# PE warm-up matmuls, finer layer-norm steps on the Vector engine, and the last output tiles moved from ScalarE to VectorE

A Trainium2 kernel in raw Bass, reviewed for correctness before it was run.

## The reference

~~~python
import math
import jax, jax.numpy as jnp
from jax import lax
import numpy as np
D_MODEL = 2048
BATCH = 1
SEQ = 256
DEPTH = 1
CHUNK = 64
SSD_EXPAND = 2
SSD_D_INNER = SSD_EXPAND * D_MODEL
SSD_HEAD_DIM = 64
SSD_HEADS = SSD_D_INNER // SSD_HEAD_DIM
SSD_GROUPS = 8
SSD_HEADS_PER_GROUP = SSD_HEADS // SSD_GROUPS
SSD_STATE = 128
SSD_CONV = 4
SSD_CONV_DIM = SSD_D_INNER + 2 * SSD_GROUPS * SSD_STATE
SSD_NORM_GROUP = SSD_D_INNER // SSD_GROUPS
ATT_HEAD_DIM = 64
ATT_Q_HEADS = D_MODEL // ATT_HEAD_DIM
ATT_KV_HEADS = 8
ATT_GROUP = ATT_Q_HEADS // ATT_KV_HEADS
ATT_Q_WIDTH = ATT_Q_HEADS * ATT_HEAD_DIM
ATT_KV_WIDTH = ATT_KV_HEADS * ATT_HEAD_DIM
ATT_WINDOW = 128
WINDOW_CHUNKS = ATT_WINDOW // CHUNK
ATT_SCALE = ATT_HEAD_DIM ** -0.5
FFN_HIDDEN = -(-8 * D_MODEL // (3 * 256)) * 256
DEEPNORM_ALPHA = (2 * DEPTH) ** 0.25
DEEPNORM_BETA = (8 * DEPTH) ** -0.25
LN_EPS = 1e-5
RMS_EPS = 1e-5
IN_WIDTHS = (SSD_D_INNER, SSD_CONV_DIM, SSD_HEADS, ATT_Q_WIDTH, ATT_KV_WIDTH, ATT_KV_WIDTH, D_MODEL, D_MODEL)
IN_SPLITS = tuple(int(s) for s in np.cumsum(IN_WIDTHS)[:-1])
N_IN = int(sum(IN_WIDTHS))
kernel_name = "hybrid_ssd_swa_sink_gated_deepnorm"
F32 = jnp.float32
def layer_norm(x, g, b):
    xf = x.astype(F32)
    mu = jnp.mean(xf, axis=-1, keepdims=True)
    xc = xf - mu
    var = jnp.mean(xc * xc, axis=-1, keepdims=True)
    return (xc * lax.rsqrt(var + LN_EPS) * g + b).astype(x.dtype)
def causal_depthwise_conv(u, w, bias):
    k_taps = w.shape[0]
    seq = u.shape[1]
    up = jnp.pad(u, ((0, 0), (k_taps - 1, 0), (0, 0)))
    out = bias + w[0] * up[:, 0:seq]
    for k in range(1, k_taps):
        out = out + w[k] * up[:, k:k + seq]
    return out
def shift_chunks(t, j):
    if j == 0:
        return t
    nc = t.shape[1]
    pad = [(0, 0), (j, 0)] + [(0, 0)] * (t.ndim - 2)
    return jnp.pad(t, pad)[:, :nc]
def ssd_chunked(xh, dt, a, bm, cm):
    b, seq = xh.shape[0], xh.shape[1]
    nc = seq // CHUNK
    G, R, P, N = SSD_GROUPS, SSD_HEADS_PER_GROUP, SSD_HEAD_DIM, SSD_STATE
    x = (xh * dt[..., None]).reshape(b, nc, CHUNK, G, R, P)
    da = jnp.transpose((dt * a).reshape(b, nc, CHUNK, G, R), (0, 3, 4, 1, 2))
    a_cum = jnp.cumsum(da, axis=-1)
    B = bm.reshape(b, nc, CHUNK, G, N)
    C = cm.reshape(b, nc, CHUNK, G, N)
    seg = a_cum[..., :, None] - a_cum[..., None, :]
    causal = jnp.tril(jnp.ones((CHUNK, CHUNK), dtype=bool))
    decay = jnp.exp(jnp.where(causal, seg, -jnp.inf))
    cb = jnp.einsum('bclgn,bcsgn->bgcls', C, B)
    w = cb[:, :, None] * decay
    y_diag = jnp.einsum('bgrcls,bcsgrp->bclgrp', w, x)
    decay_to_end = jnp.transpose(jnp.exp(a_cum[..., -1:] - a_cum), (0, 3, 4, 1, 2))
    states = jnp.einsum('bclgn,bclgrp->cbgrpn', B, x * decay_to_end[..., None])
    chunk_decay = jnp.moveaxis(jnp.exp(a_cum[..., -1]), -1, 0)
    def step(h, inp):
        s_c, d_c = inp
        return d_c[..., None, None] * h + s_c, h
    h0 = jnp.zeros((b, G, R, P, N), F32)
    _, prev = lax.scan(step, h0, (states, chunk_decay))
    decay_in = jnp.transpose(jnp.exp(a_cum), (0, 3, 4, 1, 2))
    y_off = jnp.einsum('bclgn,cbgrpn->bclgrp', C, prev) * decay_in[..., None]
    return (y_diag + y_off).reshape(b, seq, SSD_HEADS, P)
def sliding_window_sink_attention(q, k, v, sinks):
    b, seq = q.shape[0], q.shape[1]
    nc = seq // CHUNK
    q = q.reshape(b, nc, CHUNK, ATT_KV_HEADS, ATT_GROUP, ATT_HEAD_DIM)
    k = k.reshape(b, nc, CHUNK, ATT_KV_HEADS, ATT_HEAD_DIM)
    v = v.reshape(b, nc, CHUNK, ATT_KV_HEADS, ATT_HEAD_DIM)
    back_order = range(WINDOW_CHUNKS - 1, -1, -1)
    k_band = jnp.concatenate([shift_chunks(k, j) for j in back_order], axis=2)
    v_band = jnp.concatenate([shift_chunks(v, j) for j in back_order], axis=2)
    s = jnp.einsum('bclkgd,bcskd->bkgcls', q, k_band).astype(F32) * ATT_SCALE
    back = (WINDOW_CHUNKS - 1) - jnp.arange(WINDOW_CHUNKS * CHUNK) // CHUNK
    valid = jnp.arange(nc)[:, None] >= back[None, :]
    s = jnp.where(valid[:, None, :], s, -jnp.inf)
    sink = sinks.astype(F32).reshape(ATT_KV_HEADS, ATT_GROUP)[None, :, :, None, None, None]
    sink = jnp.broadcast_to(sink, s.shape[:-1] + (1,))
    p = jax.nn.softmax(jnp.concatenate([s, sink], axis=-1), axis=-1)[..., :-1]
    o = jnp.einsum('bkgcls,bcskd->bclkgd', p.astype(v.dtype), v_band)
    return o.reshape(b, seq, ATT_Q_WIDTH)
def token_mixer(x, w_in, conv_w, conv_b, dt_bias, a_log, d_skip, ssd_norm_w, sinks, w_pa, w_pb, w_o):
    b, seq, _ = x.shape
    proj = x @ w_in
    z, xbc, dt, q, k, v, ga, gb = jnp.split(proj, IN_SPLITS, axis=-1)
    xbc = jax.nn.silu(causal_depthwise_conv(xbc, conv_w, conv_b))
    xs, bm, cm = jnp.split(xbc, (SSD_D_INNER, SSD_D_INNER + SSD_GROUPS * SSD_STATE), axis=-1)
    dt = jax.nn.softplus(dt.astype(F32) + dt_bias.astype(F32))
    a = -jnp.exp(a_log.astype(F32))
    xh = xs.reshape(b, seq, SSD_HEADS, SSD_HEAD_DIM).astype(F32)
    y = ssd_chunked(xh, dt, a,
                    bm.reshape(b, seq, SSD_GROUPS, SSD_STATE).astype(F32),
                    cm.reshape(b, seq, SSD_GROUPS, SSD_STATE).astype(F32))
    y = y + d_skip.astype(F32)[:, None] * xh
    y = y.reshape(b, seq, SSD_D_INNER) * jax.nn.silu(z.astype(F32))
    yg = y.reshape(b, seq, SSD_GROUPS, SSD_NORM_GROUP)
    yg = yg * lax.rsqrt(jnp.mean(yg * yg, axis=-1, keepdims=True) + RMS_EPS)
    y_ssd = (yg.reshape(b, seq, SSD_D_INNER) * ssd_norm_w).astype(x.dtype)
    y_att = sliding_window_sink_attention(q, k, v, sinks)
    merged = jax.nn.sigmoid(ga) * (y_ssd @ w_pa) + jax.nn.sigmoid(gb) * (y_att @ w_pb)
    return merged @ w_o
def swiglu(x, w_gu, w_down):
    gate, up = jnp.split(x @ w_gu, 2, axis=-1)
    return (jax.nn.silu(gate) * up) @ w_down
def setup_inputs(seed: int = 0) -> dict:
    key = jax.random.key(seed)
    ks = jax.random.split(key, 24)
    def nrm(k, shape, scale):
        return jax.random.normal(k, shape, F32) * scale
    x = jax.random.normal(ks[0], (BATCH, SEQ, D_MODEL), F32)
    w_in = nrm(ks[1], (DEPTH, D_MODEL, N_IN), D_MODEL ** -0.5)
    conv_w = nrm(ks[2], (DEPTH, SSD_CONV, SSD_CONV_DIM), SSD_CONV ** -0.5)
    conv_b = nrm(ks[3], (DEPTH, SSD_CONV_DIM), 0.02)
    dt0 = jnp.exp(jax.random.uniform(ks[4], (DEPTH, SSD_HEADS), F32, math.log(1e-3), math.log(1e-1)))
    dt_bias = dt0 + jnp.log(-jnp.expm1(-dt0))
    a_log = jnp.log(jax.random.uniform(ks[5], (DEPTH, SSD_HEADS), F32, 1.0, 16.0))
    d_skip = 1.0 + nrm(ks[6], (DEPTH, SSD_HEADS), 0.02)
    ssd_norm_w = 1.0 + nrm(ks[7], (DEPTH, SSD_D_INNER), 0.02)
    sinks = nrm(ks[8], (DEPTH, ATT_Q_HEADS), 1.0)
    w_pa = nrm(ks[9], (DEPTH, SSD_D_INNER, D_MODEL), SSD_D_INNER ** -0.5)
    w_pb = nrm(ks[10], (DEPTH, ATT_Q_WIDTH, D_MODEL), ATT_Q_WIDTH ** -0.5)
    w_o = nrm(ks[11], (DEPTH, D_MODEL, D_MODEL), DEEPNORM_BETA * D_MODEL ** -0.5)
    ln1_g = 1.0 + nrm(ks[12], (DEPTH, D_MODEL), 0.02)
    ln1_b = nrm(ks[13], (DEPTH, D_MODEL), 0.02)
    w_gu = nrm(ks[14], (DEPTH, D_MODEL, 2 * FFN_HIDDEN), D_MODEL ** -0.5)
    w_down = nrm(ks[15], (DEPTH, FFN_HIDDEN, D_MODEL), DEEPNORM_BETA * FFN_HIDDEN ** -0.5)
    ln2_g = 1.0 + nrm(ks[16], (DEPTH, D_MODEL), 0.02)
    ln2_b = nrm(ks[17], (DEPTH, D_MODEL), 0.02)
    return {"x": x, "w_in": w_in, "conv_w": conv_w, "conv_b": conv_b, "dt_bias": dt_bias,
            "a_log": a_log, "d_skip": d_skip, "ssd_norm_w": ssd_norm_w, "sinks": sinks,
            "w_pa": w_pa, "w_pb": w_pb, "w_o": w_o, "ln1_g": ln1_g, "ln1_b": ln1_b,
            "w_gu": w_gu, "w_down": w_down, "ln2_g": ln2_g, "ln2_b": ln2_b}
def reference(x, w_in, conv_w, conv_b, dt_bias, a_log, d_skip, ssd_norm_w, sinks,
              w_pa, w_pb, w_o, ln1_g, ln1_b, w_gu, w_down, ln2_g, ln2_b):
    for i in range(DEPTH):
        h = token_mixer(x, w_in[i], conv_w[i], conv_b[i], dt_bias[i], a_log[i], d_skip[i],
                        ssd_norm_w[i], sinks[i], w_pa[i], w_pb[i], w_o[i])
        x = layer_norm(DEEPNORM_ALPHA * x + h, ln1_g[i], ln1_b[i])
        x = layer_norm(DEEPNORM_ALPHA * x + swiglu(x, w_gu[i], w_down[i]), ln2_g[i], ln2_b[i])
    return x
_drawn_inputs = setup_inputs
def setup_inputs(seed=0):
    import zlib
    import numpy as np
    out = dict(_drawn_inputs(seed))
    spreads = {}
    factors = {'conv_b': 7.481,
     'd_skip': 8.0,
     'ssd_norm_w': 8.0,
     'sinks': 56.905,
     'ln1_g': 2.783,
     'ln1_b': 2.667,
     'ln2_g': 8.444,
     'ln2_b': 8.216,
     'w_pb': 2.898}
    for name, (base, spread) in spreads.items():
        noise = np.random.default_rng([zlib.crc32(name.encode()), seed]).standard_normal(out[name].shape)
        drawn = base * np.exp(spread * noise) if base else spread * noise
        out[name] = __import__('jax').numpy.asarray(drawn.astype(out[name].dtype))
    for name, factor in factors.items():
        out[name] = (out[name] * factor).astype(out[name].dtype)
    return out
~~~

## The kernel before

This version passed the check below.

Parts that the change does not touch are left out, as marked.

~~~python
from contextlib import ExitStack
import numpy as np
import concourse.bass as bass
from concourse import mybir
F32 = mybir.dt.float32
F32R = mybir.dt.float32r
ACT = mybir.ActivationFunctionType
ALU = mybir.AluOpType
AX = mybir.AxisListType
P = 128
D_MODEL = 2048
SEQ = 256
SSD_INNER = 2 * D_MODEL
SSD_HEADS = 64
SSD_GROUPS = 8
HEADS_PER_GROUP = SSD_HEADS // SSD_GROUPS
SSD_STATE = 128
SSD_HEAD_DIM = 64
CONV_TAPS = 4
CONV_DIM = SSD_INNER + 2 * SSD_GROUPS * SSD_STATE
Q_HEADS = 32
KV_HEADS = 8
ATT_HEAD_DIM = 64
ATT_CHUNK = 64
KV_WIDTH = KV_HEADS * ATT_HEAD_DIM
FFN_HIDDEN = -(-8 * D_MODEL // (3 * 256)) * 256
ALPHA = 2 ** 0.25
ATT_SCALE = ATT_HEAD_DIM ** -0.5
LN_EPS = 1e-5
RMS_EPS = 1e-5
Z_COL = 0
XS_COL = SSD_INNER
B_COL = XS_COL + SSD_INNER
C_COL = B_COL + SSD_GROUPS * SSD_STATE
DT_COL = Z_COL + SSD_INNER + CONV_DIM
Q_COL = DT_COL + SSD_HEADS
K_COL = Q_COL + Q_HEADS * ATT_HEAD_DIM
V_COL = K_COL + KV_WIDTH
GA_COL = V_COL + KV_WIDTH
GB_COL = GA_COL + D_MODEL
RING = 4
CHUNK = 1024
KT = D_MODEL // P
KT_Y = SSD_INNER // P
KT_H = FFN_HIDDEN // P
GU_PAIRS = FFN_HIDDEN // 256
Y_TILE = [12, 16, 0, 4, 8, 20, 24, 28]
C_KV, B_KV = 0, 0
C_ATT, B_ATT = 16, 4
C_DT, B_DT = C_ATT + 8 * KV_HEADS, B_ATT + 2 * KV_HEADS
C_PB, B_PB = C_DT + 2, B_DT + 1
C_SSD, B_SSD = C_PB + 32, B_PB + 8
C_PA, B_PA = C_SSD + 24 * SSD_GROUPS, B_SSD + 6 * SSD_GROUPS
C_O, B_O = C_PA + 64, B_PA + 8
C_GU, B_GU = C_O + 32, B_O + 8
C_DN, B_DN = C_GU + 8 * GU_PAIRS, B_GU + 2 * GU_PAIRS
K_ID, K_ONES, K_CUM0, K_CUM1, K_CAUSAL, K_BAND = 0, 128, 256, 384, 512, 896
K_WIDTH = 1280
GP_CONV, GP_BIAS, GP_SKIP, GP_NORM = 0, 24, 30, 34
GP_WIDTH = 38
LN_COL = SSD_GROUPS * GP_WIDTH
PAR_WIDTH = LN_COL + 4 * KT
class Count:
    def __init__(self, base, step=0, i=None):
        self.base, self.step, self.i = base, step, i
    def __add__(self, n):
        return Count(self.base + n, self.step, self.i)
    def value(self):
        return self.base if self.i is None else self.i * self.step + self.base
def at(i, base, step):
    return Count(base + step * i) if isinstance(i, int) else Count(base, step, i)
def wait(eng, sem, count):
    count = count if isinstance(count, Count) else Count(count)
    if count.i is None and count.base <= 0:
        return
    eng.wait_ge(sem, count.value())
class Chain:
# ... lines 78 to 82 left out
    def wait(self):
        if self.loop is None:
            self.eng.wait_ge(self.sem, self.total)
        else:
            i, first, per, entry = self.loop
            self.eng.wait_ge(self.sem, i * per + (self.total - first * per))
# ... lines 89 to 91 left out
    def enter(self, i, first, per):
        self.loop = (i, first, per, self.total)
    def leave(self, times):
        i, first, per, entry = self.loop
        assert self.total - entry == per, self.total - entry
# ... lines 97 to 102 left out
def hybrid_trunk(nc, x_t, w_in, heads, sinks, w_pa, w_pb, w_o, w_gu, w_down, consts, params, out_t):
    with ExitStack() as ctx:
        def sem(name):
            return ctx.enter_context(nc.semaphore(name))
        KB = 1024
# ... lines 108 to 197 left out
        ps = ctx.enter_context(nc.psum_tensor("ps", [P, 4, 2, SEQ], F32))
        pw = ctx.enter_context(nc.psum_tensor("pw", [P, 4, 512], F32))
        c_rows = nc.dram_tensor("c_rows", (SSD_GROUPS, HEADS_PER_GROUP * SEQ), F32, kind="Internal").ap()
# ... lines 201 to 221 left out
        seg_ready, decay_done = sem("seg_ready"), sem("decay_done")
        conv_done, conv_silu_done, z_silu_done = sem("conv_done"), sem("conv_silu_done"), sem("z_silu_done")
        xt_done, x_dt_ready = sem("xt_done"), sem("x_dt_ready")
        weights_ready, y_done = sem("weights_ready"), sem("y_done")
        gated, squared, square_summed = sem("gated"), sem("squared"), sem("square_summed")
        norm_summed, var_ready, sqrt_done, y_ready = sem("norm_summed"), sem("var_ready"), sem("sqrt_done"), sem("y_ready")
        y_hi_done, y_lo_done = sem("y_hi_done"), sem("y_lo_done")
        merged_ready, merged_hi_done, merged_lo_done = sem("merged_ready"), sem("merged_hi_done"), sem("merged_lo_done")
        ln_acc_ready, ln_summed, ln_shifted = sem("ln_acc_ready"), sem("ln_summed"), sem("ln_shifted")
        ln_squared, ln_sq_ready, ln_sq_summed = sem("ln_squared"), sem("ln_sq_ready"), sem("ln_sq_summed")
        ln_var_ready = sem("ln_var_ready")
        ln_sqrt_done, ln_scaled = sem("ln_sqrt_done"), sem("ln_scaled")
        x1_hi_done, x1_lo_done = sem("x1_hi_done"), sem("x1_lo_done")
        gate_silu, h_taken, h_hi_done, h_lo_done = (
            sem("gate_silu"), sem("h_taken"), sem("h_hi_done"), sem("h_lo_done"))
        out_ready, out_stored = sem("out_ready"), sem("out_stored")
        dve_step = sem("dve_step")
        block = ctx.enter_context(nc.Block())
        @block.sync
        def _(sp):
            def load(c, src):
                wait(sp, lo_split, c + (1 - RING))
                slot = c.base % RING
                n = src.shape[2]
                sp.dma_start(raw[:, slot, :].rearrange("p (k n) -> p k n", n=n), src).then_inc(raw_landed[slot], 16)
            def wide(w, kc, cols):
                return w[kc * 512:(kc + 1) * 512, cols].rearrange("(k p) n -> p k n", p=P)
            def tall(w, kc, cols):
                return w[kc * 1024:(kc + 1) * 1024, cols].rearrange("(k p) n -> p k n", p=P)
            def load_block(c, w, cols, n):
                for kc in range(n):
                    load(c + kc, wide(w, kc, cols))
            for n in range(4):
                for kc in range(4):
                    if n == 0:
                        sp.dma_start(x_raw[:, 4 * kc:4 * kc + 4, :], x_t[512 * kc:512 * kc + 512].rearrange(
                            "(k p) t -> p k t", p=P)).then_inc(x_landed[kc], 16)
                    load(Count(C_KV + 4 * n + kc), wide(w_in, kc, slice(K_COL + 256 * n, K_COL + 256 * (n + 1))))
            with sp.Fori(0, KV_HEADS) as j:
                c = at(j, C_ATT, 8)
                load_block(c, w_in, ds(j, 256, Q_COL, 256), 4)
                load_block(c + 4, w_in, ds(j, 256, GB_COL, 256), 4)
            for kc in range(2):
                load(Count(C_DT + kc), tall(w_in, kc, slice(DT_COL, DT_COL + P)))
            with sp.Fori(0, 4) as i:
                for b in range(2):
                    load_block(at(i, C_PB + 4 * b, 8), w_pb, ds(i, 512, 256 * b, 256), 4)
            with sp.Fori(0, SSD_GROUPS) as g:
                c = at(g, C_SSD, 24)
                for b in range(2):
# ... lines 272 to 278 left out
                load_block(c + 20, w_in, ds(g, 256, GA_COL, 256), 4)
            with sp.Fori(0, 4) as i:
                for b in range(2):
                    load_block(at(i, C_PA + 8 * b, 16), w_pa, ds(i, 512, 256 * b, 256), 8)
            with sp.Fori(0, 4) as i:
                for b in range(2):
                    load_block(at(i, C_O + 4 * b, 8), w_o, ds(i, 512, 256 * b, 256), 4)
            with sp.Fori(0, GU_PAIRS) as i:
                load_block(at(i, C_GU, 8), w_gu, ds(i, 256, 0, 256), 4)
                load_block(at(i, C_GU + 4, 8), w_gu, ds(i, 256, FFN_HIDDEN, 256), 4)
            with sp.Fori(0, 2) as i:
                for b in range(4):
                    load_block(at(i, C_DN + 11 * b, 44), w_down, ds(i, 1024, 256 * b, 256), 11)
            out_v = out_t.rearrange("(k p) t -> p k t", p=P)
            for n in range(4):
                sp.wait_ge(out_ready, 4 * (n + 1))
                sp.dma_start(out_v[:, 4 * n:4 * n + 4, :], res[:, 4 * n:4 * n + 4, :]).then_inc(out_stored, 16)
            sp.wait_ge(out_stored, 64)
        @block.gpsimd
        def _(pool):
            pool.dma_start(cst[:], consts).then_inc(consts_landed, 16)
            pool.dma_start(par[:], params).then_inc(consts_landed, 16)
            pool.dma_start(sink_b[:], sinks.to_broadcast([P, Q_HEADS])).then_inc(consts_landed, 16)
            pool.dma_start(hd[:], heads).then_inc(consts_landed, 16)
            pool.wait_ge(block_evacuated, B_KV + 2)
            for half in range(2):
                for odd in range(2):
                    dst = kd[64 * half:64 * half + 64].rearrange("p (a b) t -> p b a t", b=2)[:, odd]
                    pool.dma_start(dst, kv_fm[64 * odd:64 * odd + 64, 0:4, :]).then_inc(k_spread, 16)
            pool.wait_ge(cum_copied, 1)
            pool.dma_start(c_rows.rearrange("g (h t) -> (g h) t", h=HEADS_PER_GROUP), dts[0][:]).then_inc(cum_stored, 16)
            pool.wait_ge(cum_stored, 16)
            def spread_rows(g):
                pool.dma_start(c_row[:].rearrange("p h t -> p (h t)"),
                               c_rows[ds(g, 1, 0, 1), :].to_broadcast([P, HEADS_PER_GROUP * SEQ])
                               ).then_inc(c_row_landed, 16)
            spread_rows(0)
# ... lines 316 to 319 left out
        def _(pe):
            def multiply(c, b, wide, pair, kts, rhs_hi, rhs_lo, rhs_hl, first, last):
# ... lines 322 to 326 left out
                for m in pair:
                    bank = 2 * (b.base % 2) + m
                    for n, kt in enumerate(kts):
                        o = n * 256 + m * P if wide else n * P
                        start = first and n == 0
                        if rhs_hl is not None:
                            pe.matmul(ps[:, bank, :, :], w_hi[:, slot, o:o + P], rhs_hl(kt),
                                      start=start, stop=False, skip_group_check=True)
                        else:
                            pe.matmul(ps[:, bank, 0, :], w_hi[:, slot, o:o + P], rhs_hi(kt),
                                      start=start, stop=False, skip_group_check=True)
                            pe.matmul(ps[:, bank, 1, :], w_hi[:, slot, o:o + P], rhs_lo(kt),
                                      start=False, stop=False, skip_group_check=True)
                        mm = pe.matmul(ps[:, bank, 1, :], w_lo[:, slot, o:o + P], rhs_hi(kt),
                                       start=False, stop=last and n == len(kts) - 1, skip_group_check=True)
                mm.then_inc(chunk_multiplied, 1)
            def hl(buf):
                return dict(rhs_hi=lambda kt: buf[:, kt, 0, :], rhs_lo=None, rhs_hl=lambda kt: buf[:, kt, :, :])
            X, YA, M, X1, H = hl(x_hl), hl(yatt_hl), hl(merged_hl), hl(x1_hl), hl(h_hl)
            Y = dict(rhs_hi=lambda kt: y_hi[:, Y_TILE[kt // 4] + kt % 4, :], rhs_lo=lambda kt: y_lo[:, kt, :], rhs_hl=None)
            def wide(c, b, kc, n, src):
                multiply(c + kc, b, True, (0, 1), range(4 * kc, 4 * kc + 4), first=kc == 0, last=kc == n - 1, **src)
            def tall(c, b, kc, m, src):
                multiply(c + kc, b, False, (m,), range(8 * kc, 8 * kc + 8), first=kc == 0, last=kc == 1, **src)
            def turn(out, in_):
                return pe.transpose(out, in_, ident)
            for n in range(4):
                for kc in range(4):
                    if n == 0:
                        pe.wait_ge(x_lo_done, kc + 1)
                    wide(Count(C_KV + 4 * n), Count(B_KV + n), kc, 4, X)
            def att_scores(j):
                wait(pe, block_evacuated, at(j, B_ATT + 1, 2))
                wait(pe, k_picked, at(j, 1, 1))
                for h in range(4):
                    kk = kz[:, h % 2, :]
                    pe.matmul(pw[:, 0, P * h:P * h + P], q_fm[:, h // 2, 0:P], kk[:, 0:P],
                              start=True, stop=True, skip_group_check=True)
                    mm = pe.matmul(pw[:, 1 + h // 2, 256 * (h % 2):256 * (h % 2) + 256], q_fm[:, h // 2, P:2 * P], kk,
                                   start=True, stop=True, skip_group_check=True)
                mm.then_inc(scores_done, 1)
            def att_turn_probs(j):
# ... lines 369 to 372 left out
            def att_values(j):
                wait(pe, probs_copied, at(j, 1, 1))
                wait(pe, v_picked, at(j, 1, 1))
                for h in range(4):
                    o = ATT_HEAD_DIM * h
                    pe.matmul(pw[:, 3, o:o + 64], prob_t[:, 3 * h, :], v_cur[:, 0, :],
                              start=True, stop=True, skip_group_check=True)
                    pe.matmul(pw[:, 3, 256 + o:256 + o + 64], prob_t[:, 3 * h + 1, :], v_cur[:, 0, :],
                              start=True, stop=False, skip_group_check=True)
                    mm = pe.matmul(pw[:, 3, 256 + o:256 + o + 64], prob_t[:, 3 * h + 2, :], v_cur[:, 1, :],
                                   start=False, stop=True, skip_group_check=True)
# ... lines 384 to 457 left out
            def ssd_turn_x(g):
# ... lines 459 to 463 left out
                pe.matmul(pw[:, 2, 256:384], xc[:, 4, P:2 * P], xc[:, 5, P:2 * P], start=True, stop=True,
                          skip_group_check=True).then_inc(xt_done, 1)
            def ssd_mix(g):
                wait(pe, x_dt_ready, at(g, 2, 2))
# ... lines 468 to 477 left out
            def ssd_norm(g):
                wait(pe, square_summed, at(g, 1, 1))
                pe.matmul(pw[:, 0, 0:256], ones, stat[:], start=True, stop=True,
                          skip_group_check=True).then_inc(norm_summed, 1)
            def ssd(g, first=False, last=False):
                c, b = at(g, C_SSD, 24), at(g, B_SSD, 6)
# ... lines 484 to 511 left out
                wide(Count(C_PA + 8), Count(B_PA + 1), kc, 8, Y)
            with pe.Fori(1, 4) as i:
                for n in range(2):
                    for kc in range(8):
                        wide(at(i, C_PA + 8 * n, 16), at(i, B_PA + n, 2), kc, 8, Y)
            for kc in range(4):
                pe.wait_ge(merged_lo_done, 2 * kc + 2)
                wide(Count(C_O), Count(B_O), kc, 4, M)
            for kc in range(4):
                wide(Count(C_O + 4), Count(B_O + 1), kc, 4, M)
            def ln_sum(count):
                pe.wait_ge(ln_acc_ready, count)
                pe.matmul(pw[:, 0, 0:256], ones, acc[:, 0, :], start=True, stop=True,
                          skip_group_check=True).then_inc(ln_summed, 1)
            def layer_norm(n):
                ln_sum(2 * n + 2)
                pe.wait_ge(ln_sq_ready, n + 1)
                pe.matmul(pw[:, 1, 0:256], ones, acc[:, 1, :], start=True, stop=True,
                          skip_group_check=True).then_inc(ln_sq_summed, 1)
            for n in range(2):
                for kc in range(4):
                    wide(Count(C_O + 8 + 4 * n), Count(B_O + 2 + n), kc, 4, M)
                    if n == 0 and kc == 1:
                        ln_sum(1)
            with pe.Fori(2, 4) as i:
                for n in range(2):
                    for kc in range(4):
                        wide(at(i, C_O + 4 * n, 8), at(i, B_O + n, 2), kc, 4, M)
            layer_norm(0)
            for kc in range(4):
                pe.wait_ge(x1_lo_done, 4 * kc + 4)
                wide(Count(C_GU), Count(B_GU), kc, 4, X1)
            for kc in range(4):
                wide(Count(C_GU + 4), Count(B_GU + 1), kc, 4, X1)
            with pe.Fori(1, GU_PAIRS) as i:
                for n in range(2):
                    for kc in range(4):
                        wide(at(i, C_GU + 4 * n, 8), at(i, B_GU + n, 2), kc, 4, X1)
            for kc in range(11):
                pe.wait_ge(h_lo_done, 2 * kc + 2)
                wide(Count(C_DN), Count(B_DN), kc, 11, H)
            for n in range(1, 4):
                for kc in range(11):
                    wide(Count(C_DN + 11 * n), Count(B_DN + n), kc, 11, H)
                    if n == 2 and kc == 1:
                        ln_sum(3)
            with pe.Fori(1, 2) as i:
                for n in range(4):
                    for kc in range(11):
                        wide(at(i, C_DN + 11 * n, 44), at(i, B_DN + n, 4), kc, 11, H)
            layer_norm(1)
        @block.scalar
        def _(act):
            A = nc.scalar.activation
# ... lines 566 to 742 left out
            def o_block(i, n, after_pa=False, square=False):
                for u in range(4):
# ... lines 745 to 749 left out
                    if u == 2:
                        copy_low(at(i, B_O + n - 1, 2), at(i, C_O + 4 * n - 1, 8))
                    if u == 3 and after_pa:
                        merged_hi(3, 1)
            def ln_square_first(n):
                act.wait_ge(ln_shifted, 7 * n + 1)
                A(sq4[:], res[:, 0:4, :], ACT.Square).then_inc(ln_squared, 1)
            def ln_square(count, cols):
                wait(act, ln_shifted, count)
                A(sq2[:], res[:, cols, :], ACT.Square).then_inc(ln_squared, 1)
            def o_square(i, n):
                ln_square(at(i, n, 2), ds(i * 2, 2, 2 * n, 2))
            o_block(0, 0, after_pa=True)
            o_block(0, 1)
            o_block(1, 0)
            for u in range(4):
                split(Count(C_O + 12 + u))
                if u == 1:
                    ln_square_first(0)
                if u == 2:
                    copy_low(Count(B_O + 2), Count(C_O + 11))
                if u == 3:
                    o_square(1, 0)
            with act.Fori(2, 4) as i:
                o_block(i, 0, square=True)
                o_block(i, 1, square=True)
            def layer_norm(n):
                act.wait_ge(ln_var_ready, n + 1)
                A(lrstd[:], lstat[:], ACT.Sqrt).then_inc(ln_sqrt_done, 1)
                for k in range(KT):
                    act.wait_ge(ln_scaled, k + 1 if n == 0 else KT + k // 4 + 1)
                    gain, bias = (par[:, LN_COL + KT * (2 * n + m) + k:LN_COL + KT * (2 * n + m) + k + 1] for m in range(2))
                    if n == 0:
                        A(x1_hl[:, k, 0, :], res[:, k, :], ACT.Identity, bias=bias).then_inc(x1_hi_done, 1)
                    else:
                        A(res[:, k, :], res[:, k, :], ACT.Identity, bias=bias, scale=gain).then_inc(out_ready, 1)
            def h_hi(i):
                wait(act, h_taken, at(i, 1, 1))
                A(h_hl[:, ds(i, 2, 0, 2), 0, :], t2[:], ACT.Copy).then_inc(h_hi_done, 1)
            def gate_up(i, first=False):
                c, b = at(i, C_GU, 8), at(i, B_GU, 2)
                for u in range(8):
                    split(c + u)
                    if u == 2:
                        copy_low(b + (-1), c + (-1))
                    if u == 3:
                        if first:
                            o_square(3, 1)
                            layer_norm(0)
                        else:
                            h_hi(i - 1)
                    if u == 6:
# ... lines 802 to 831 left out
        def _(dve):
            V = nc.vector
            chain = Chain(dve, dve_step)
            def split(c):
                slot = c.base % RING
                wait(dve, hi_split, c + 1)
                V.tensor_tensor(w_lo[:, slot, :], raw[:, slot, :], w_hi[:, slot, :].bitcast(F32),
                                ALU.subtract).then_inc(lo_split, 1)
            def take(b, out, pair=2, rows=P):
                wait(dve, low_copied, b + 1)
                p_ = b.base % 2
                src, lo = ps[0:rows, 2 * p_:2 * p_ + pair, 0, :], low[0:rows, p_, 0:pair, :]
                V.tensor_tensor(out, src, lo, ALU.add).then_inc(block_evacuated, 1)
            def taken(b):
                wait(dve, block_evacuated, b + 1)
            V.memset(kz[:], 0.0).then_inc(dve_step, 1)
            chain.total += 1
            for c in range(16):
                if c < 4:
                    dve.wait_ge(x_hi_done, c + 1)
                    V.tensor_tensor(x_hl[:, 4 * c:4 * c + 4, 1, :], x_raw[:, 4 * c:4 * c + 4, :],
                                    x_hl[:, 4 * c:4 * c + 4, 0, :].bitcast(F32), ALU.subtract).then_inc(x_lo_done, 1)
                split(Count(c))
                if c >= 6 and c % 4 == 2:
# ... lines 856 to 879 left out
            def att_shift(j):
                for t in range(2):
                    V.tensor_tensor(halves[t], halves[t], over(peak[:, t, :], P * (t + 1)), ALU.subtract)
                V.tensor_tensor(sink_d[:, 0, :], sink(j), peak[:, 0, :], ALU.subtract)
                V.tensor_tensor(sink_d[:, 1, :], sink(j), peak[:, 1, :], ALU.subtract).then_inc(shifted, 1)
            def att_denominator(j):
                wait(dve, exp_done, at(j, 1, 1))
# ... lines 887 to 896 left out
            def att_lo(j):
                wait(dve, yatt_hi_done, at(j, 1, 1))
                V.tensor_tensor(yatt_hl[:, ds(j, 2, 0, 2), 1, :], pw[:, 3, :].rearrange("p (f t) -> p f t", f=2),
                                yatt_hl[:, ds(j, 2, 0, 2), 0, :].bitcast(F32), ALU.subtract).then_inc(yatt_lo_done, 1)
            def pick_k(j):
                V.tensor_copy(kz[0:64, 0, :], kd[0:64, ds(j, 1, 0, 1), :].rearrange("p a t -> p (a t)"))
# ... lines 903 to 945 left out
            def softplus_exponent():
                taken(Count(B_DT))
                chain.link(V.tensor_scalar(dts[0][:], dts[0][:], hd[:, 0:1], None, ALU.add))
                chain.link(V.tensor_scalar(dts[1][:], dts[0][:], -1.0, None, ALU.mult))
                V.tensor_tensor(dts[1][:], dts[1][:], dts[0][:], ALU.min).then_inc(dt_neg_abs, 1)
            e, s, s2, p = dts[2], dts[3], dts[4], dts[1]
            def softplus_argument():
# ... lines 953 to 1006 left out
            pb_block(3, 1, neg_cum)
            V.memset(conv_in[:], 0.0).then_inc(dve_step, 1)
            chain.total += 1
            chain.wait()
# ... lines 1011 to 1045 left out
            def ssd_weights(g, half):
                wait(dve, decay_done, at(g, half + 1, 2))
                v = weights[:, 4 * half:4 * half + 4, :]
                V.tensor_tensor(v, v, cb[:].unsqueeze(1).to_broadcast([P, 4, 384]), ALU.mult).then_inc(weights_ready, 1)
            def ssd_skip(g):
                wait(dve, y_done, at(g, 1, 1))
# ... lines 1052 to 1059 left out
            def ssd_square_sum(g):
                wait(dve, squared, at(g, 1, 1))
                V.tensor_reduce(stat[:], square[:].rearrange("p f t -> p t f"), AX.X, ALU.add).then_inc(square_summed, 1)
            def ssd_var(g):
                wait(dve, norm_summed, at(g, 1, 1))
                V.tensor_scalar(rstd[:], pw[:, 0, 0:256], float(SSD_GROUPS) / SSD_INNER, RMS_EPS,
                                ALU.mult, ALU.add).then_inc(var_ready, 1)
            def ssd_rstd(g):
                wait(dve, sqrt_done, at(g, 1, 1))
# ... lines 1069 to 1075 left out
            def y_lo_part(n):
                dve.wait_ge(y_hi_done, n + 1)
                o = Y_TILE[n]
                V.tensor_tensor(y_lo[:, 4 * n:4 * n + 4, :], y_plain[:, 4 * n:4 * n + 4, :],
                                y_hi[:, o:o + 4, :].bitcast(F32), ALU.subtract).then_inc(y_lo_done, 1)
            def ssd(g, first=False, last=False):
                c, b = at(g, C_SSD, 24), at(g, B_SSD, 6)
# ... lines 1083 to 1129 left out
            def pa_take(i, n):
# ... lines 1131 to 1135 left out
                chain.link(V.tensor_tensor(tmp[:], tmp[:], gates[:, cols, 0, :], ALU.mult))
                V.tensor_tensor(tmp[:], tmp[:], gates[:, cols, 1, :], ALU.add).then_inc(merged_ready, 1)
            def merged_lo(i, n):
                cols = ds(i, 4, 2 * n, 2)
                wait(dve, merged_hi_done, at(i, n + 1, 2))
                V.tensor_tensor(merged_hl[:, cols, 1, :], tmp[:], merged_hl[:, cols, 0, :].bitcast(F32),
                                ALU.subtract).then_inc(merged_lo_done, 1)
            last = SSD_GROUPS - 1
            for u in range(8):
# ... lines 1145 to 1173 left out
            def first_residual(b, cols, x, start, done=None):
# ... lines 1175 to 1181 left out
                else:
                    chain.link(V.tensor_tensor(acc[:, 0, :], acc[:, 0, :], res[:, 2, :], ALU.add))
                    V.tensor_tensor(acc[:, 0, :], acc[:, 0, :], res[:, 3, :], ALU.add).then_inc(ln_acc_ready, 1)
            def over2(v):
                return v[:].unsqueeze(1).to_broadcast([P, 2, SEQ])
            def over4(v):
                return v[:].unsqueeze(1).to_broadcast([P, 4, SEQ])
            def ln_shift(n):
                dve.wait_ge(ln_summed, 2 * n + 1)
                chain.link(V.tensor_scalar(shift[:], pw[:, 0, 0:256], 1.0 / (4 * P), None, ALU.mult))
                V.tensor_tensor(res[:, 0:4, :], res[:, 0:4, :], over4(shift), ALU.subtract).then_inc(ln_shifted, 1)
                dve.wait_ge(ln_shifted, 7 * n + 1)
                chain.link(V.tensor_reduce(acc[:, 0, :], res[:, 0:4, :].rearrange("p f t -> p t f"), AX.X, ALU.add))
# ... lines 1195 to 1202 left out
            def tile_of(buf, i, step, base):
                return buf[:, ds(i, step, base, 1), :].rearrange("p a t -> p (a t)")
            def add_tiles(into, tiles, done):
                chain.link(V.tensor_tensor(into, into, tiles[0], ALU.add))
                ins = V.tensor_tensor(into, into, tiles[1], ALU.add)
# ... lines 1208 to 1211 left out
            def next_residual(b, i, step, base, count, done=None):
                take(b, t2[:])
                taken(b)
                V.tensor_tensor(res[:, ds(i, step, base, 2), :], t2[:], x_term[:], ALU.add).then_inc(ln_shifted, 1)
                wait(dve, ln_shifted, count)
                add_tiles(acc[:, 0, :], [tile_of(res, i, step, base + m) for m in range(2)], done)
            def add_squares(count, done=None):
                wait(dve, ln_squared, count)
                add_tiles(acc[:, 1, :], [sq2[:, m, :] for m in range(2)], done)
            def o_step(u, i, n, start=False, last=False):
                if u == 1:
                    x_part(ds(i, 4, 2 * n, 2), x_hl)
                if u == 2:
                    if start:
                        ln_first_squares(0)
                    next_residual(at(i, B_O + n, 2), i, 4, 2 * n, at(i, n, 2), ln_acc_ready if last else None)
                if u == 3:
                    add_squares(at(i, n, 2), ln_sq_ready if last else None)
            for u in range(4):
                split(Count(C_O + u))
# ... lines 1232 to 1238 left out
                    if u == 2:
                        first_residual(Count(B_O + b - 1), slice(2 * b - 2, 2 * b), x_hl, b == 1)
            for u in range(4):
                split(Count(C_O + 12 + u))
                if u == 1:
                    ln_shift(0)
                o_step(u, 1, 0, start=True)
            with dve.Fori(2, 4) as i:
                chain.enter(i, 2, 12)
                for n in range(2):
                    for u in range(4):
                        split(at(i, C_O + 4 * n + u, 8))
                        o_step(u, i, n - 1)
            chain.leave(2)
            def layer_norm(n):
                def centre(k):
                    r = res[:, 4 * k:4 * k + 4, :]
                    chain.link(V.tensor_tensor(r, r, over4(delta), ALU.subtract))
                dve.wait_ge(ln_summed, 2 * n + 2)
                chain.link(V.tensor_scalar(delta[:], pw[:, 0, 0:256], 1.0 / D_MODEL, None, ALU.mult))
                chain.link(V.tensor_tensor(delta_sq[:], delta[:], delta[:], ALU.mult))
                chain.link(V.tensor_scalar(delta_sq[:], delta_sq[:], LN_EPS, None, ALU.subtract))
                dve.wait_ge(ln_sq_summed, n + 1)
                V.scalar_tensor_tensor(lstat[:], pw[:, 1, 0:256], 1.0 / D_MODEL, delta_sq[:], ALU.mult, ALU.subtract
                                       ).then_inc(ln_var_ready, 1)
                centre(0)
                dve.wait_ge(ln_sqrt_done, n + 1)
                chain.link(V.reciprocal(lrstd[:], lrstd[:]))
                def x1_lo(k):
                    dve.wait_ge(x1_hi_done, k + 1)
                    bias = par[:, LN_COL + KT + k:LN_COL + KT + k + 1]
                    V.scalar_tensor_tensor(x1_hl[:, k, 1, :], res[:, k, :], bias, x1_hl[:, k, 0, :].bitcast(F32),
                                           ALU.add, ALU.subtract).then_inc(x1_lo_done, 1)
                if n == 0:
                    for k in range(KT):
                        if k % 4 == 0 and k > 0:
                            centre(k // 4)
                        gain = par[:, LN_COL + k:LN_COL + k + 1]
                        V.scalar_tensor_tensor(res[:, k, :], res[:, k, :], gain, lrstd[:], ALU.mult, ALU.mult
                                               ).then_inc(ln_scaled, 1)
                        if k >= 2:
                            x1_lo(k - 2)
                    x1_lo(KT - 2)
                    x1_lo(KT - 1)
                else:
                    for k in range(4):
                        if k > 0:
                            centre(k)
                        r = res[:, 4 * k:4 * k + 4, :]
                        V.tensor_tensor(r, r, over4(lrstd), ALU.mult).then_inc(ln_scaled, 1)
            def up_take(i):
                b = at(i, B_GU + 1, 2)
                take(b, t2[:])
                wait(dve, gate_silu, at(i, 1, 1))
                taken(b)
                V.tensor_tensor(t2[:], t2[:], gate_g[:], ALU.mult).then_inc(h_taken, 1)
            def h_lo(i):
                wait(dve, h_hi_done, at(i, 1, 1))
                cols = ds(i, 2, 0, 2)
                V.tensor_tensor(h_hl[:, cols, 1, :], t2[:], h_hl[:, cols, 0, :].bitcast(F32), ALU.subtract
                                ).then_inc(h_lo_done, 1)
            def gate_up(i, first=False):
                c, b = at(i, C_GU, 8), at(i, B_GU, 2)
                for u in range(8):
                    split(c + u)
                    if u == 1 and first:
                        o_step(1, 3, 1)
                    if u == 2:
                        if first:
                            o_step(2, 3, 1, last=True)
                            o_step(3, 3, 1, last=True)
                        else:
                            up_take(i - 1)
                    if u == 3 and first:
                        layer_norm(0)
                    if u == 4 and not first:
                        h_lo(i - 1)
                    if u == 6:
                        take(b, gate_g[:])
            gate_up(0, first=True)
            with dve.Fori(1, GU_PAIRS) as i:
                gate_up(i)
            def down_step(u, i, n, start=False, last=False):
                if u == 1:
                    x_part(ds(i, 8, 2 * n, 2), x1_hl)
                if u == 2:
                    if start:
                        ln_first_squares(1)
                    next_residual(at(i, B_DN + n, 4), i, 8, 2 * n, at(i, 7 + n, 4), ln_acc_ready if last else None)
                if u == 3:
                    add_squares(at(i, 7 + n, 4), ln_sq_ready if last else None)
            def down(i, first=False):
                for n in range(4):
                    for u in range(11):
                        split(at(i, C_DN + 11 * n + u, 44))
                        if not first:
                            down_step(u, i, n - 1)
                            continue
                        if n == 0 and u == 2:
                            up_take(GU_PAIRS - 1)
                        if n == 0 and u == 4:
                            h_lo(GU_PAIRS - 1)
                        if n in (1, 2) and u == 2:
                            first_residual(Count(B_DN + n - 1), slice(2 * n - 2, 2 * n), x1_hl, n == 1)
                        if n == 3:
# ... lines 1344 to 1372 left out
def kernel(**inputs):
    import concourse.bacc as bacc
    from concourse.bass_utils import run_bass_kernel_spmd
    a = {n: np.asarray(v) for n, v in inputs.items()}
    def tiles(v):
        return v.reshape(-1, P).T
    groups = []
# ... lines 1380 to 1402 left out
    for name in arrays:
        arrays[name] = np.ascontiguousarray(arrays[name])
        args.append(nc.dram_tensor(name, arrays[name].shape, mybir.dt.from_np(arrays[name].dtype), kind="ExternalInput").ap())
    out = nc.dram_tensor("out_t", (D_MODEL, SEQ), F32, kind="ExternalOutput").ap()
# ... lines 1407 to 1410 left out
~~~

## The change

The change keeps TensorE's clock from dropping at the start and around both layer norms by issuing throwaway matmuls into a PSUM bank that is idle at those times. It starts the first layer norm earlier on VectorE, ahead of two weight splits, centres the first tiles in halves, and finishes the low parts in groups of four so that the gate/up matmuls can begin sooner. In the final norm VectorE applies gain and bias to the last four tiles while ScalarE does the other twelve, and the last store waits on both engines.

~~~diff
--- before.py
+++ after.py
@@ -53,8 +53,11 @@
 C_PA, B_PA = C_SSD + 24 * SSD_GROUPS, B_SSD + 6 * SSD_GROUPS
 C_O, B_O = C_PA + 64, B_PA + 8
 C_GU, B_GU = C_O + 32, B_O + 8
 C_DN, B_DN = C_GU + 8 * GU_PAIRS, B_GU + 2 * GU_PAIRS
+DVE_BIASES = 4
+WARM_START = 11
+WARM_LN = (7, 14)
 K_ID, K_ONES, K_CUM0, K_CUM1, K_CAUSAL, K_BAND = 0, 128, 256, 384, 512, 896
 K_WIDTH = 1280
 GP_CONV, GP_BIAS, GP_SKIP, GP_NORM = 0, 24, 30, 34
 GP_WIDTH = 38
@@ -233,8 +236,9 @@
         ln_sqrt_done, ln_scaled = sem("ln_sqrt_done"), sem("ln_scaled")
         x1_hi_done, x1_lo_done = sem("x1_hi_done"), sem("x1_lo_done")
         gate_silu, h_taken, h_hi_done, h_lo_done = (
             sem("gate_silu"), sem("h_taken"), sem("h_hi_done"), sem("h_lo_done"))
+        out_ready_dve = sem("out_ready_dve")
         out_ready, out_stored = sem("out_ready"), sem("out_stored")
         dve_step = sem("dve_step")
         block = ctx.enter_context(nc.Block())
         @block.sync
@@ -290,9 +294,11 @@
                 for b in range(4):
                     load_block(at(i, C_DN + 11 * b, 44), w_down, ds(i, 1024, 256 * b, 256), 11)
             out_v = out_t.rearrange("(k p) t -> p k t", p=P)
             for n in range(4):
-                sp.wait_ge(out_ready, 4 * (n + 1))
+                sp.wait_ge(out_ready, min(4 * (n + 1), KT - DVE_BIASES))
+                if n == 3:
+                    sp.wait_ge(out_ready_dve, DVE_BIASES)
                 sp.dma_start(out_v[:, 4 * n:4 * n + 4, :], res[:, 4 * n:4 * n + 4, :]).then_inc(out_stored, 16)
             sp.wait_ge(out_stored, 64)
         @block.gpsimd
         def _(pool):
@@ -341,16 +347,22 @@
                                        start=False, stop=last and n == len(kts) - 1, skip_group_check=True)
                 mm.then_inc(chunk_multiplied, 1)
             def hl(buf):
                 return dict(rhs_hi=lambda kt: buf[:, kt, 0, :], rhs_lo=None, rhs_hl=lambda kt: buf[:, kt, :, :])
+            def keep_warm(times, operand):
+                for n in range(times):
+                    pe.matmul(pw[:, 3, 0:256], operand[:, 0:P], operand[:, 0:256], start=True, stop=True,
+                              skip_group_check=True)
             X, YA, M, X1, H = hl(x_hl), hl(yatt_hl), hl(merged_hl), hl(x1_hl), hl(h_hl)
             Y = dict(rhs_hi=lambda kt: y_hi[:, Y_TILE[kt // 4] + kt % 4, :], rhs_lo=lambda kt: y_lo[:, kt, :], rhs_hl=None)
             def wide(c, b, kc, n, src):
                 multiply(c + kc, b, True, (0, 1), range(4 * kc, 4 * kc + 4), first=kc == 0, last=kc == n - 1, **src)
             def tall(c, b, kc, m, src):
                 multiply(c + kc, b, False, (m,), range(8 * kc, 8 * kc + 8), first=kc == 0, last=kc == 1, **src)
             def turn(out, in_):
                 return pe.transpose(out, in_, ident)
+            pe.wait_ge(dve_step, 1)
+            keep_warm(WARM_START, kz[:, 0, :])
             for n in range(4):
                 for kc in range(4):
                     if n == 0:
                         pe.wait_ge(x_lo_done, kc + 1)
@@ -523,8 +535,9 @@
                 pe.wait_ge(ln_acc_ready, count)
                 pe.matmul(pw[:, 0, 0:256], ones, acc[:, 0, :], start=True, stop=True,
                           skip_group_check=True).then_inc(ln_summed, 1)
             def layer_norm(n):
+                keep_warm(WARM_LN[0], cst)
                 ln_sum(2 * n + 2)
                 pe.wait_ge(ln_sq_ready, n + 1)
                 pe.matmul(pw[:, 1, 0:256], ones, acc[:, 1, :], start=True, stop=True,
                           skip_group_check=True).then_inc(ln_sq_summed, 1)
@@ -537,8 +550,9 @@
                 for n in range(2):
                     for kc in range(4):
                         wide(at(i, C_O + 4 * n, 8), at(i, B_O + n, 2), kc, 4, M)
             layer_norm(0)
+            keep_warm(WARM_LN[1], cst)
             for kc in range(4):
                 pe.wait_ge(x1_lo_done, 4 * kc + 4)
                 wide(Count(C_GU), Count(B_GU), kc, 4, X1)
             for kc in range(4):
@@ -775,9 +789,9 @@
                 o_block(i, 1, square=True)
             def layer_norm(n):
                 act.wait_ge(ln_var_ready, n + 1)
                 A(lrstd[:], lstat[:], ACT.Sqrt).then_inc(ln_sqrt_done, 1)
-                for k in range(KT):
+                for k in range(KT if n == 0 else KT - DVE_BIASES):
                     act.wait_ge(ln_scaled, k + 1 if n == 0 else KT + k // 4 + 1)
                     gain, bias = (par[:, LN_COL + KT * (2 * n + m) + k:LN_COL + KT * (2 * n + m) + k + 1] for m in range(2))
                     if n == 0:
                         A(x1_hl[:, k, 0, :], res[:, k, :], ACT.Identity, bias=bias).then_inc(x1_hi_done, 1)
@@ -1250,19 +1264,19 @@
                         split(at(i, C_O + 4 * n + u, 8))
                         o_step(u, i, n - 1)
             chain.leave(2)
             def layer_norm(n):
-                def centre(k):
-                    r = res[:, 4 * k:4 * k + 4, :]
-                    chain.link(V.tensor_tensor(r, r, over4(delta), ALU.subtract))
+                def centre(k, tiles=4):
+                    r = res[:, k:k + tiles, :]
+                    chain.link(V.tensor_tensor(r, r, delta[:].unsqueeze(1).to_broadcast([P, tiles, SEQ]), ALU.subtract))
                 dve.wait_ge(ln_summed, 2 * n + 2)
                 chain.link(V.tensor_scalar(delta[:], pw[:, 0, 0:256], 1.0 / D_MODEL, None, ALU.mult))
                 chain.link(V.tensor_tensor(delta_sq[:], delta[:], delta[:], ALU.mult))
                 chain.link(V.tensor_scalar(delta_sq[:], delta_sq[:], LN_EPS, None, ALU.subtract))
                 dve.wait_ge(ln_sq_summed, n + 1)
                 V.scalar_tensor_tensor(lstat[:], pw[:, 1, 0:256], 1.0 / D_MODEL, delta_sq[:], ALU.mult, ALU.subtract
                                        ).then_inc(ln_var_ready, 1)
-                centre(0)
+                centre(0, 2)
                 dve.wait_ge(ln_sqrt_done, n + 1)
                 chain.link(V.reciprocal(lrstd[:], lrstd[:]))
                 def x1_lo(k):
                     dve.wait_ge(x1_hi_done, k + 1)
@@ -1270,23 +1284,31 @@
                     V.scalar_tensor_tensor(x1_hl[:, k, 1, :], res[:, k, :], bias, x1_hl[:, k, 0, :].bitcast(F32),
                                            ALU.add, ALU.subtract).then_inc(x1_lo_done, 1)
                 if n == 0:
                     for k in range(KT):
+                        if k == 2:
+                            centre(2, 2)
                         if k % 4 == 0 and k > 0:
-                            centre(k // 4)
+                            centre(k)
                         gain = par[:, LN_COL + k:LN_COL + k + 1]
                         V.scalar_tensor_tensor(res[:, k, :], res[:, k, :], gain, lrstd[:], ALU.mult, ALU.mult
                                                ).then_inc(ln_scaled, 1)
-                        if k >= 2:
+                        if k % 4 >= 2:
                             x1_lo(k - 2)
-                    x1_lo(KT - 2)
-                    x1_lo(KT - 1)
+                        if k % 4 == 3:
+                            x1_lo(k - 1)
+                            x1_lo(k)
                 else:
-                    for k in range(4):
+                    centre(2, 2)
+                    for k in range(0, KT, 4):
                         if k > 0:
                             centre(k)
-                        r = res[:, 4 * k:4 * k + 4, :]
+                        r = res[:, k:k + 4, :]
                         V.tensor_tensor(r, r, over4(lrstd), ALU.mult).then_inc(ln_scaled, 1)
+                    dve.wait_ge(ln_scaled, KT + 4)
+                    for k in range(KT - DVE_BIASES, KT):
+                        gain, bias = (par[:, LN_COL + KT * m + k:LN_COL + KT * m + k + 1] for m in (2, 3))
+                        V.tensor_scalar(res[:, k, :], res[:, k, :], gain, bias, ALU.mult, ALU.add).then_inc(out_ready_dve, 1)
             def up_take(i):
                 b = at(i, B_GU + 1, 2)
                 take(b, t2[:])
                 wait(dve, gate_silu, at(i, 1, 1))
@@ -1298,20 +1320,18 @@
                 V.tensor_tensor(h_hl[:, cols, 1, :], t2[:], h_hl[:, cols, 0, :].bitcast(F32), ALU.subtract
                                 ).then_inc(h_lo_done, 1)
             def gate_up(i, first=False):
                 c, b = at(i, C_GU, 8), at(i, B_GU, 2)
+                if first:
+                    o_step(1, 3, 1)
                 for u in range(8):
+                    if u == 2 and first:
+                        o_step(2, 3, 1, last=True)
+                        o_step(3, 3, 1, last=True)
+                        layer_norm(0)
                     split(c + u)
-                    if u == 1 and first:
-                        o_step(1, 3, 1)
-                    if u == 2:
-                        if first:
-                            o_step(2, 3, 1, last=True)
-                            o_step(3, 3, 1, last=True)
-                        else:
-                            up_take(i - 1)
-                    if u == 3 and first:
-                        layer_norm(0)
+                    if u == 2 and not first:
+                        up_take(i - 1)
                     if u == 4 and not first:
                         h_lo(i - 1)
                     if u == 6:
                         take(b, gate_g[:])
~~~

## The check

The check is the build for the chip, then a run in the instruction-level simulator with its race detector on. The run must end, and the outputs must be finite and agree with the reference within bounds. The ways it can end:

A. it passes
B. a data race: two accesses to the same memory (SBUF, PSUM or DRAM) that nothing orders, a PSUM bank conflict among them
C. a semaphore race: a wait that different increments can meet, or an increment or clear that is not ordered with a wait and can change what the wait sees
D. deadlock or hang: instructions wait on each other for ever, whether the build finds the cycle, the simulator stops, or the run times out
E. NaN or inf turns up in an output or on the way
F. wrong values: finite, but they differ from the reference by more than the check allows
G. a read of memory that was never written or still holds another tile's data, or an access out of bounds
H. the build refuses the kernel: no space, an operand or instruction that the hardware rules do not allow, or a check of the builder such as low-precision accumulation
I. the chip stops the program with an error

## The review, before the run

**Warm-up matmuls, start.** `pe.wait_ge(dve_step, 1)` is met only by the `kz` memset, the first VectorE instruction and the first `dve_step` increment. The memset covers all of `kz`, so both operands are written. The next write of `kz` is `pick_k`. By then VectorE has waited on `low_copied` in `take`, which follows ScalarE's wait on a PE `chunk_multiplied`, later in PE order than these reads. The write-after-read is closed.

**Warm-up matmuls, PSUM.** They write `pw[:, 3, 0:256]`. `ps` and `pw` fill four banks each, so bank 3 of `pw` shares nothing with `ps`. The layer norm uses `pw` banks 0 and 1. Visible readers of bank 3 are in attention (`att_lo`). Any in the omitted SSD lines precede `y_lo_done`, on which the PA matmuls depend, and later `merged_lo_done`. `start=True` clears written-bits for the whole bank (the Trainium skill, PSUM page), but no group is open there at any of the call sites. Repeated PE writes to one region complete in order.

**`cst` operand.** Columns 0 to 255 are identity and ones, finite, loaded in one DMA and already used by PE. `ones` must survive to the second norm. The SBUF layout is omitted, so an overlay on the identity columns cannot be excluded by sight. It is unlikely, as `cst` is a single tensor.

**Reordered `gate_up(0)`: deadlock.** VectorE now runs splits `c` and `c+1`, then the last residual and `layer_norm(0)`, then split `c+2`.
- `take(B_O+7)` needs `copy_low`, which ScalarE issues after its own split `c+2`. The load of `C_GU+2` needs `lo_split >= C_GU-1`, already reached.
- ScalarE's split `c+3` precedes its `layer_norm(0)`. Its load needs `lo_split >= C_GU`, met by the O loop. Its slot should need `chunk_multiplied >= C_GU`, met when PE finishes O.
- PE's `ln_sum(2)` needs only `ln_acc_ready`. GU chunk 0 needs `x1_lo_done >= 4` and split `c`, both available. Chunks 2 and 3 wait for splits issued after the norm.

No cycle is found.

**Reused buffers.** `o_step(1, 3, 1)` rewrites `x_term` earlier. Its previous reader is the add that incremented `ln_shifted`, and `next_residual` waited for it. `sq2` is safe: ScalarE waits for `ln_shifted` 7, after the previous `add_squares`.

**First norm.** `centre(0, 2)`, `centre(2, 2)`, then `centre(4)`, `centre(8)`, `centre(12)` cover 16 tiles once. Each goes through `chain.link`, outside the counted loops, so the per-trip count of 12 is untouched. `x1_lo` runs 0; 1, 2, 3; 4; 5, 6, 7; and so on, all 16 in order. `x1_lo(3)` needs `x1_hi_done >= 4`, and `ln_scaled` is 4 by then. Reading `res` after the gain is ordered through ScalarE's wait on `ln_scaled` and VectorE's wait on `x1_hi_done`.

**Last norm.** `ln_scaled` rises 16 + 4 = 20, matching `dve.wait_ge(ln_scaled, KT + 4)`. ScalarE takes tiles 0 to 11 with waits 17 to 19. VectorE takes 12 to 15. The tiles are disjoint.

**Stores.** `out_ready` reaches 12, against waits of 4, 8, 12, 12. `out_ready_dve` reaches 4, and the fourth store waits for it.

**Operands and numerics.** Gain and bias columns use `m in (2, 3)`, the same as `2*n+m` for n = 1. `tensor_scalar` takes two `[P, 1]` pointers from `par`, one dtype, as the Trainium skill's VectorE page requires. The in-place access is element for element, in fp32.

**Least trust:** the throwaway writes to `pw` bank 3 and reads of `cst`, because the omitted SSD code and SBUF layout decide who else uses them.

A 0.86, B 0.05, C 0.01, D 0.02, E 0.005, F 0.015, G 0.015, H 0.02, I 0.005

Forecast: A

## The result

The version passed the check.

## Which parts matter

Each of these was run through the same check:

- the change without its part at lines 1274 to 1313 (from `if k % 4 == 0 and k > 0:`) of the kernel before: failed with a data race ("RaceCondition: Single-core race (core 0) / READ(res_105) without proper synchronization with prior op WRITE(res_105) which is DVE instruction #1266, but this READ is only synchronized with DVE instructions through #1265. / Prior Instruction I-9637 : DVE TensorScalarPtr out=[dt.float32@res_105_set+512:[[4096, 128], [1, 256]]] in=[dt.float32@res_105_set+512:[[4096, 128], [1, 256]], dt.float32@par_54_set+306:[[368, 128], [1, 1]], dt.float32@lrstd_115_set:[[256, 128], [1, 256]]] op0=AluOpType.mult reverse0=False op1=AluOpType.mult reverse1=False apply_transp")

## Why

The pass rests on ordering that is written out for every second access to `res`, and the run with a part left out shows a centring call that falls outside that ordering.

**Centring in the first norm.** `centre` now takes a first tile, `r = res[:, k:k + tiles, :]`, where it used to take a group number. The calls `centre(0, 2)`, `centre(2, 2)` and `centre(k)` at k = 4, 8 and 12 cover tiles 0 to 15 once. Each centring therefore touches only tiles that no gain multiply has written yet.

The part-out run brought back `centre(k // 4)` beside the new definition, together with the old order of the low parts, the old last-norm loop and the old place of the norm. At k = 4 that is `centre(1)`, which reads tiles 1 to 4. The message names the earlier write: `res` at +512 is tile 2 (512 / 256), and `par` at +306 is `LN_COL` + 2 (304 + 2). It is therefore the gain multiply at k = 2 of the first norm.

By k = 4 the old sequence had called `x1_lo(0)` and `x1_lo(1)`. The latter waits for `x1_hi_done` 2, which proves only the gains of tiles 0 and 1. Nothing made VectorE wait for the gain of tile 2, so its own read of that tile was unordered. The message does not print the reader; `centre(1)` follows from this count. Whether the inserted `if k == 2` lines stayed in that run is not settled, and the count holds either way. The old calls would also have left tiles 7 to 15 uncentred, but the run stopped at the race.

**Low parts.** `x1_lo(k)` reads tile k after the gain on the same engine. The path is `.then_inc(ln_scaled, 1)`, ScalarE's `act.wait_ge(ln_scaled, k + 1 ...)`, its `x1_hi_done`, then `dve.wait_ge(x1_hi_done, k + 1)`. In the new order `x1_lo(1)`, `x1_lo(2)` and `x1_lo(3)` follow gain 3 in the code, so each count they need is reachable. `x1_lo_done` still rises in tile order, which suits PE's waits for 4, 8, 12 and 16.

**Last norm.** VectorE rewrites tiles 12 to 15 in place after scaling them. `dve.wait_ge(ln_scaled, KT + 4)` asks for 20, which is 16 + 4 group multiplies. Without it the gain-and-bias read would follow the scaling write with no wait, the kind of pair the detector reported (not run). ScalarE stops at tile 11, so no tile gets its gain and bias from both engines.

**Last store.** `out_ready` now ends at 12, so `min(4 * (n + 1), KT - DVE_BIASES)` keeps the fourth wait reachable. `sp.wait_ge(out_ready_dve, DVE_BIASES)` covers the other four tiles. An unchanged wait for 16 could never be met (not run).

**Norm moved ahead of two splits.** VectorE enters `layer_norm(0)` after splits `c` and `c + 1`. The last `add_squares` before it needs ScalarE's `o_square(3, 1)`, which follows ScalarE's split of `c + 3`. The load of that chunk waits for `lo_split` at `C_GU + 3 + 1 - 4 = C_GU`, a count VectorE reached at the end of the O blocks. The norm therefore holds up nothing it depends on.

**Warm-up matmuls.** The first batch waits for the `kz` memset through `pe.wait_ge(dve_step, 1)`. All batches write `pw[:, 3, 0:256]`, while the norms use banks 0 and 1.

The one part-out run does not test the warm-up matmuls, the store waits or the moved splits separately. Their safety rests on the pass of the whole and on reading; `Chain.link`, the SSD readers of `pw` and the on-chip layout are left out above.

## On a chip

The pass says nothing about whether 11, 7 and 14 throwaway matmuls keep the clock up: the Trainium skill's TensorE page describes a free-running activity window of about 3.4 µs, so the effect depends on real timing and phase. No timing or chip run is shown for this version.

## The review in hindsight

The forecast was right. The step that decided it was the count in the first norm: the centring calls "cover 16 tiles once", together with "Reading `res` after the gain is ordered through ScalarE's wait on `ln_scaled` and VectorE's wait on `x1_hi_done`". The part-out run failed exactly where a centring call overlapped tiles already scaled and that path did not yet reach the write.

One real gap remains. The review matched `dve.wait_ge(ln_scaled, KT + 4)` by number without saying that the wait is what orders VectorE's in-place gain-and-bias pass after its scaling pass. Its least trust went to the warm-up matmuls because the lines that decide them are left out; no run shown tests them apart from the whole.

The remark that an overlay on `cst` is "unlikely, as `cst` is a single tensor" closes nothing, since hand placement could still overlap it; the lines that would settle it are left out.

## What to carry to other kernels

When a helper's argument changes its unit, here from group number to tile number, recompute the range of every caller: a stale caller can land on tiles that a later step has already rewritten. In hand-synchronised code, program order on VectorE does not order a read after a write; find the wait that covers that exact write, and count how far it reaches. The part-out run was reported as a race because the wait reached one instruction short of the named write. A longer wait would not have mended the wrong tile range (not run).
